# A change to a kernel

A Trainium2 kernel in raw Bass. Each change is traced through the code before it is run; then its result is given, and at the end why.

## The inputs

From the reference program:

~~~python
D_MODEL = 1024
BATCH = 1
SEQ = 512
DEPTH = 1
MOBA_HEADS = 8
MOBA_HEAD_DIM = 64
MOBA_BLOCK = 256
MOBA_TOPK = 3
MOBA_Q_CHUNK = 16
MOBA_WIDTH = MOBA_HEADS * MOBA_HEAD_DIM
DIFF_HEADS = 4
DIFF_HEAD_DIM = 64
DIFF_Q_BLOCK = 128
DIFF_WIDTH = DIFF_HEADS * 2 * DIFF_HEAD_DIM
N_BRANCHES = 2
IN_COLS = 3 * MOBA_WIDTH + 3 * DIFF_WIDTH + N_BRANCHES * D_MODEL
D_FF = -(-8 * D_MODEL // (3 * 256)) * 256
NORM_EPS = 1e-6
SUBLN_EPS = 1e-5
ALIBI_MAX_BIAS = 8.0
NEG = -1e30
GLA_HEADS = 4
GLA_DK = 64
GLA_DV = 128
GLA_GATE_RANK = 16
GLA_GATE_TAU = 16.0
GLA_CHUNK = 64
GLA_QK = GLA_HEADS * GLA_DK
GLA_V = GLA_HEADS * GLA_DV
ATTN_HEADS = 8
ATTN_HEAD_DIM = 64
ATTN_DIM = ATTN_HEADS * ATTN_HEAD_DIM
DILATED_PAIRS = ((128, 1), (512, 4), (2048, 16))
ATTN_BLOCK = 128
MIX_WIDTH = GLA_V + ATTN_DIM
IN_SPLITS = (GLA_QK, GLA_QK, GLA_V, GLA_V, GLA_GATE_RANK, ATTN_DIM, ATTN_DIM, ATTN_DIM)
IN_WIDTH = sum(IN_SPLITS)
D_FF_2 = 2816
CONV_WIDTH = 3
N_MOD = 6
EPS = 1e-6
def setup_inputs(seed=0):
    out = dict(first_inputs(seed))
    for name, value in second_inputs(seed + 1).items():
        if name != "x":
            out[name + "_2"] = value
    return out
def setup_inputs(seed=0):
    import zlib
    import numpy as np
    out = dict(_drawn_inputs(seed))
    spreads = {}
    factors = {'lam_q1': 29.962,
     'b_ada_2': 3.995,
     'norm1_g_2': 8.0,
     'gla_w_gate_2': 2.951,
     'gla_b_gate_2': 40.913,
     'gla_norm_g_2': 8.0,
     'q_norm_g_2': 8.0,
     'k_norm_g_2': 8.0,
     'norm2_g_2': 8.0,
     'conv_b_2': 8.0}
    for name, (base, spread) in spreads.items():
        noise = np.random.default_rng([zlib.crc32(name.encode()), seed]).standard_normal(out[name].shape)
        drawn = base * np.exp(spread * noise) if base else spread * noise
        out[name] = __import__('jax').numpy.asarray(drawn.astype(out[name].dtype))
    for name, factor in factors.items():
        out[name] = (out[name] * factor).astype(out[name].dtype)
    return out
~~~

## The kernel

This version passes the check below. Parts that the changes do not touch are left out, as marked.

~~~python
from contextlib import ExitStack, contextmanager
import numpy as np
import concourse.bass as bass
from concourse import mybir
F32 = mybir.dt.float32
F32R = mybir.dt.float32r
I32 = mybir.dt.int32
ACT = mybir.ActivationFunctionType
ALU = mybir.AluOpType
P = 128
S = 512
NT = S // P
D = 1024
KD = D // P
FF = 2816
NF = FF // P
SLOTS = 3
KU = 8
# ... lines 19 to 34 left out
def slopes_table():
    moba, diff = slopes_first()
    dil = [2.0 ** (-(h + 1)) for h in range(8)]
    return [float(v) for v in moba] + [float(v) for v in np.repeat(diff, 2)] + dil
VEC_COLS = [("norm_mix_pre_g", 8), ("norm_mix_post_g", 8), ("norm_ffn_pre_g", 8), ("norm_ffn_post_g", 8),
            ("norm1_g_2", 8), ("norm2_g_2", 8), ("b_ada_2", 48), ("gla_b_gate_2", 2), ("diff_subln_g", 1),
            ("gla_norm_g_2", 1), ("c_2", 8), ("conv_b_2", 44), ("conv_w_2", 132), ("q_norm_g_2", 1), ("k_norm_g_2", 1)]
VEC_AT = {}
VECS = 0
# ... lines 44 to 53 stand in the diff
    def next(self, signal, ahead=0, times=1):
        unit, credit = signals[signal.name]
        key = (signal.name, ahead)
        self.n[key] = self.n.get(key, 0) + times
        value = self.n[key] - ahead + credit
        if self.loop is None:
            assert value > 0, f"below 1: {key}"
            return value * unit
        i, per, start = self.loop
        assert key in per, f"not in the loop: {key}"
        assert start[key] + times - ahead + credit > 0, f"starts below 1: {key}"
        return i * (per[key] * unit) + value * unit
    def skip(self, signal, times, ahead=0):
# ... lines 67 to 72 left out
    def repeat(self, times, counts):
        per = {((k[0].name, k[1]) if isinstance(k, tuple) else (k.name, 0)): v for k, v in counts.items()}
        start = {k: self.n.get(k, 0) for k in per}
        with self.eng.Fori(0, times) as i:
            self.loop = (i, per, start)
            yield i
            self.loop = None
        bad = {k: self.n.get(k, 0) - start[k] for k in per
               if self.n.get(k, 0) - start[k] != per[k]}
        assert not bad, f"waits in one iteration: {bad}"
        for k in per:
            self.n[k] = start[k] + per[k] * times
signals = {}
def build(nc, a, out):
    with ExitStack() as ctx:
# ... lines 88 to 100 left out
        def signal(name, unit=1, credit=0):
            sem = ctx.enter_context(nc.semaphore(name))
            signals[sem.name] = (unit, credit)
            return sem
# ... lines 105 to 114 left out
        modc = sb("modc", [48])
# ... lines 116 to 128 left out
        xT = sb("xT", [KD, S])
# ... lines 130 to 133 left out
        h_hi = sb("h_hi", [KD, S], F32R)
        h_lo = sb("h_lo", [KD, S], F32R)
        (oT,), _ = region(h_at, ("oT", [KD, S], F32))
        tmp_at = base[0]
        hbuf = sb("hbuf", [2, S])
        sq = sb("sq", [2, S])
        sqacc = sb("sqacc", [S])
        rstd = sb("rstd", [S])
        big_at = base[0]
        assert big_at + NF * S * 8 <= nc.sbuf_usable_end, (big_at, nc.sbuf_usable_end)
        (f_hi, f_lo), _ = region(big_at, ("f_hi", [NF, S], F32R), ("f_lo", [NF, S], F32R))
# ... lines 145 to 156 left out
        (sil, fbuf, cval, cgate), _ = region(tmp_at, ("sil", [S], F32), ("fbuf", [S], F32), ("cval", [S], F32),
                                             ("cgate", [S], F32))
# ... lines 159 to 176 left out
        bank = [ctx.enter_context(nc.psum_tensor(f"bank{i}", [P, S], F32)) for i in range(8)]
        G0, G1, S0, S1, T0, T1, O0, O1 = bank
        G, SB_, TB, OB = (G0, G1), (S0, S1), (T0, T1), (O0, O1)
# ... lines 180 to 185 left out
        split_ready = [signal(f"split_ready{s}", credit=1) for s in range(SLOTS)]
        unit_done = [signal(f"unit_done{s}", credit=1) for s in range(SLOTS)]
# ... lines 188 to 229 left out
        drained = [signal("drained0", credit=1), signal("drained1", credit=1)]
        drained_x = [signal("drained_x0", credit=1), signal("drained_x1", credit=1)]
        sq_g = [signal("sq_g0"), signal("sq_g1")]
        sq_used = [signal("sq_used0", credit=1), signal("sq_used1", credit=1)]
        silu_r = signal("silu_r", credit=1)
        gate_pre, gate_read, up_read = signal("gate_pre"), signal("gate_read", credit=1), signal("up_read", credit=1)
        x_sq_r = signal("x_sq_r")
        f_f32 = signal("f_f32", credit=1)
        f_hi_r = signal("f_hi_r")
# ... lines 239 to 245 stand in the diff
        z_copied = signal("z_copied")
        z_ln = signal("z_ln")
        gv_staged = signal("gv_staged")
# ... lines 249 to 267 left out
        def col(name, k=0):
            return cols[:, bass.ds(k + VEC_AT[name], 1)]
        block = ctx.enter_context(nc.Block())
        @block.gpsimd
        def _(pool):
            w = Waits(pool)
            step = signal("pool_step")
            def then(ins):
                ins.then_inc(step, 1)
                pool.wait_ge(step, w.next(step))
# ... lines 278 to 292 left out
            def ada_chunk(c, last=False):
                pool.wait_ge(ada_mm, w.next(ada_mm, ahead=1))
# ... lines 295 to 320 left out
        def _(sp):
            w = Waits(sp)
            def load(slot, src, k0=0, k1=KU):
                sp.wait_ge(split_ready[slot], w.next(split_ready[slot], ahead=1))
                sp.dma_start(raw[:, slot, k0:k1, :], src.rearrange("p (k c) -> p k c", c=P)).then_inc(raw_in[slot], 16)
            def tile(name, t, k0=0, k1=KU):
                return a[name][bass.ds(t, 1), :, k0 * P:k1 * P].rearrange("t p n -> (t p) n")
            sp.dma_start(cols[:, :], a["cols"]).then_inc(vec_in, 16)
            sp.dma_start(lamv[:, :, :], a["lam"]).then_inc(vec_in, 16)
            for k in range(0, KD, 2):
                sp.dma_start(xT[:, k:k + 2, :], a["x"][:, k:k + 2, :]).then_inc(x_in[k // 2], 16)
            per3 = {(split_ready[s], 1): 1 for s in range(3)}
# ... lines 333 to 335 left out
            per3 = {(split_ready[s], 1): 1 for s in range(3)}
# ... lines 337 to 342 left out
            def gate_round(c):
                load(0, tile("w_in", 24 + c))
                load(1, tile("w_in", 32 + c))
                load(2, tile("w_branch", c))
            gate_round(0)
            with w.repeat(7, per3) as c:
                gate_round(c + 1)
            def two_tiles(name):
# ... lines 351 to 385 stand in the diff
                sp.wait_ge(drained_x[k % 2], w.next(drained_x[k % 2]))
                sp.dma_start(out[:, k, :], xT[:, k, :]).then_inc(stored, 16)
            sp.wait_ge(stored, 16 * KD)
        @block.tensor
        def _(pe):
            w = Waits(pe)
            for free in (v_turned, ada_mm, *unit_done):
                pe.sem_inc(free, 1)
            def products(to, slot, hi, lo, k0=0, k1=KU, rhs0=0, K=KU, first=0, fresh=False, late=None):
                if k0 == 0:
                    pe.wait_ge(split_ready[slot], w.next(split_ready[slot]))
                for k in range(k0, k1):
                    if fresh:
                        pe.wait_ge(h_ready, w.next(h_ready))
                    if late and k == k1 - 1:
                        pe.wait_ge(late, w.next(late))
                    for n, (wt, act_) in enumerate(((w_hi, hi), (w_hi, lo), (w_lo, hi))):
                        last = pe.matmul(to[:, :], wt[:, slot, k, :], act_[:, rhs0 + k, :],
                                         start=(k == first and n == 0), stop=(k == K - 1 and n == 2))
                return last
            def unit(to, slot, hi, lo, k0=0, k1=KU, **kw):
                last = products(to, slot, hi, lo, k0, k1, **kw)
                if k1 == KU:
                    last.then_inc(unit_done[slot], 1)
            def sum_squares():
                w.skip(sq_g[0], 4)
                w.skip(sq_used[1], 4)
                pe.wait_ge(sq_used[0], w.next(sq_used[0], times=4))
                pe.matmul(S0[:, :], ones[:, :], sqacc[:, :], start=True, stop=False)
                pe.wait_ge(sq_g[1], w.next(sq_g[1], times=4))
                pe.matmul(S0[:, :], ones[:, :], sq[:, 1, :], start=False, stop=True).then_inc(ms_ready, 1)
            def sum_squares_by_tile():
                for k in range(KD):
                    pe.wait_ge(sq_g[k % 2], w.next(sq_g[k % 2]))
                    pe.matmul(S0[:, :], ones[:, :], sq[:, k % 2, :], start=(k == 0),
                              stop=(k == KD - 1)).then_inc(sq_used[k % 2] if k < KD - 1 else ms_ready, 1)
                for g in range(2):
                    w.skip(sq_used[g], 4)
            def two_units(to, slots, squares=False):
                for slot in slots:
                    pe.wait_ge(split_ready[slot], w.next(split_ready[slot]))
                for k in range(KU):
                    pe.wait_ge(h_ready, w.next(h_ready))
                    for g, slot in enumerate(slots):
                        for n, (wt, act_) in enumerate(((w_hi, h_hi), (w_hi, h_lo), (w_lo, h_hi))):
                            last = pe.matmul(to[g][:, :], wt[:, slot, k, :], act_[:, k, :],
                                             start=(k == 0 and n == 0), stop=(k == KU - 1 and n == 2))
                        if k == KU - 1:
                            last.then_inc(unit_done[slot], 1)
                    if squares:
                        pe.wait_ge(x_sq_r, w.next(x_sq_r))
                        last = pe.matmul(S0[:, :], ones[:, :], x_sq[:, k, :], start=(k == 0), stop=(k == KU - 1))
                        if k == KU - 1:
                            last.then_inc(ms_ready, 1)
# ... lines 440 to 459 left out
            def attention(kind, nxt):
# ... lines 461 to 516 left out
                if kind == "diff":
                    pe.wait_ge(y_f32, w.next(y_f32, ahead=1))
                pe.wait_ge(yt_tok, w.next(yt_tok, times=2))
# ... lines 520 to 539 left out
            pe.wait_ge(y_ready, w.next(y_ready, times=KD))
            def gates(first=False):
                pe.wait_ge(siga, w.next(siga, ahead=1))
                if first:
                    w.skip(sigb, 1, ahead=1)
                else:
                    unit(G0, 0, h_hi, h_lo)
                    pe.wait_ge(sigb, w.next(sigb, ahead=1))
                    unit(G1, 1, h_hi, h_lo)
                pe.wait_ge(m_f32, w.next(m_f32, ahead=1))
# ... lines 550 to 552 left out
            with w.repeat(7, {(siga, 1): 1, (sigb, 1): 1, (m_f32, 1): 1,
                              **{split_ready[s]: 1 for s in range(3)}}):
                gates()
            def two_tiles(hi, lo, read, times, late=None):
                def pair(late=None):
                    for s in range(2):
                        pe.wait_ge(read[s], w.next(read[s], ahead=1))
                        unit(G[s], s, hi, lo, late=None if s else late)
                if late:
                    pair(late)
# ... lines 563 to 581 stand in the diff
                with w.repeat(3, {**{split_ready[s]: 2 for s in range(3)}, (read[0], 1): 1, (read[1], 1): 1}):
                    pair()
            pe.wait_ge(m_ready, w.next(m_ready, times=KD - 1))
            pe.wait_ge(siga, w.next(siga, times=8))
            pe.wait_ge(sigb, w.next(sigb, times=8))
            two_tiles(m_hi, m_lo, drained, 3, late=m_ready)
            sum_squares()
            ffn(gate_read, up_read, True)
# ... lines 590 to 596 stand in the diff
                last = pe.matmul(TB[t][:, :], wgate[0:16, P * t:P * t + P], glr[0:16, :], start=True, stop=True)
            last.then_inc(z_done, 1)
            head_bank = (S0, S1, O0, O1)
# ... lines 600 to 606 stand in the diff
                    if h == 0:
                        pe.wait_ge(z_copied, w.next(z_copied, times=2))
                    if h >= 2:
# ... lines 610 to 626 left out
            pe.wait_ge(g_evac, w.next(g_evac, times=2))
            w.skip(k_staged, 8)
            project(0, 3, "dil")
            pe.wait_ge(gv_evac, w.next(gv_evac, times=2))
            pe.wait_ge(lev_read, w.next(lev_read, times=4))
# ... lines 632 to 637 left out
            pe.wait_ge(kb_evac, w.next(kb_evac, times=2))
# ... lines 639 to 686 left out
        def _(act):
# ... lines 688 to 690 left out
            def then(ins):
                ins.then_inc(act_step, 1)
                act.wait_ge(act_step, w.next(act_step))
            def split_hi(s, K=KU):
                act.wait_ge(raw_in[s], w.next(raw_in[s]))
                act.wait_ge(unit_done[s], w.next(unit_done[s], ahead=1))
                act.activation(w_hi[:, s, 0:K, :], raw[:, s, 0:K, :], ACT.Copy).then_inc(hi_ready[s], 1)
# ... lines 698 to 763 left out
            def attention(kind, nxt, i, tile):
# ... lines 765 to 790 left out
                act.activation(y_hi[:, bass.ds(tile, 1), :].rearrange("p a s -> p (a s)"), yf[:, :], ACT.Copy).then_inc(y_hi_r, 1)
# ... lines 792 to 806 left out
            def gates(c, last=False):
                act.wait_ge(unit_done[0], w.next(unit_done[0]))
                act.activation(sig[:, 0, :], G0[:, :], ACT.Sigmoid).then_inc(siga, 1)
                split_hi(0)
                act.wait_ge(unit_done[1], w.next(unit_done[1]))
                act.activation(sig[:, 1, :], G1[:, :], ACT.Sigmoid).then_inc(sigb, 1)
                split_hi(1)
                if not last:
                    split_hi(2)
                act.wait_ge(m_f32, w.next(m_f32))
                act.activation(m_hi[:, bass.ds(c, 1), :].rearrange("p a s -> p (a s)"), mbuf[:, :], ACT.Copy).then_inc(m_hi_r, 1)
            act.preload_act_table_set("sigmoid_and_others")
            with w.repeat(7, {unit_done[0]: 1, unit_done[1]: 1, m_f32: 1,
                              **{raw_in[s]: 1 for s in range(3)}, **{(unit_done[s], 1): 1 for s in range(3)}}) as c:
                gates(c)
            gates(7, last=True)
            act.preload_act_table_set("natural_log_exp_and_others")
            w.start(unit_done, "w_out")
            def out_tile(g, c):
                act.wait_ge(sq_used[g], w.next(sq_used[g], ahead=1))
                act.activation(sq[:, g, :], G[g][:, :], ACT.Square).then_inc(sq_g[g], 1)
                act.activation(oT[:, bass.ds(c, 1), :].rearrange("p a s -> p (a s)"), G[g][:, :], ACT.Copy).then_inc(drained[g], 1)
            def x_tile(g, c):
# ... lines 830 to 840 stand in the diff
                    square(k, xT[:, k, :])
            inverse_rms()
            for k in range(KD):
# ... lines 844 to 899 stand in the diff
                    act.activation(gq[:, n, :], src, ACT.Copy, scale=0.125).then_inc(g_evac, 1)
                elif n < 4:
                    act.activation(gk[:, n - 2, :], src, ACT.Copy).then_inc(g_evac, 1)
                elif n < 8:
                    if n >= 5:
                        act.wait_ge(gv_turned, w.next(gv_turned))
                    else:
                        act.wait_ge(b_ready, w.next(b_ready, times=2))
# ... lines 908 to 910 left out
                else:
                    act.activation(gres[:, n - 8, :], src, ACT.Copy).then_inc(g_evac, 1)
                split_hi(s)
                if n == 0:
                    act.wait_ge(z_done, w.next(z_done))
                    for t in range(2):
                        z, l = zs[t]
                        act.activation(z[:, :], TB[t][:, :], ACT.Identity, bias=col("gla_b_gate_2", t)).then_inc(z_copied, 1)
                    act.wait_ge(z_copied, w.next(z_copied, times=2))
# ... lines 920 to 928 left out
            act.wait_ge(g_evac, w.next(g_evac, times=13))
            act.activation(gres[:, :, :], gres[:, :, :], ACT.Silu).then_inc(gres_r, 1)
            act.preload_act_table_set("natural_log_exp_and_others")
            def chunk_hi(c):
                act.wait_ge(gy_f32, w.next(gy_f32))
                act.activation(y_hi[:, 0:4, P * c:P * c + P], gyf[:, :].rearrange("p (h q) -> p h q", q=P),
                               ACT.Copy).then_inc(gy_hi, 1)
# ... lines 936 to 950 left out
            split_hi(1)
            chunk_hi(NCH - 1)
            stage_v()
            split_hi(2)
            qk_inverse_rms(1)
            w.skip(t_done, 16)
            with w.repeat(3, {**common, **staging, t_done: 4, qk_ms: 2, act_step: 4}) as i:
                attention("dil", "dil", 0, i + 4)
# ... lines 959 to 990 stand in the diff
            w = Waits(dve)
            for free in (q_taken, k_taken, y_f32, m_f32, *sq_used, f_f32, conv_gd, conv_vd, *drained_x, ada_out, gate_read, up_read,
                         y_ready, m_ready, f_ready, *split_ready, gy_ready):
                dve.sem_inc(free, 1)
            for free in (s_read, yt_tok, h_ready, x_ready):
                dve.sem_inc(free, 2)
            dve.sem_inc(lev_read, 4)
            def then(ins):
                ins.then_inc(dve_step, 1)
                dve.wait_ge(dve_step, w.next(dve_step))
            def at_k(t, k):
                return t[:, bass.ds(k, 1), :].rearrange("p a s -> p (a s)")
            def split_lo(s, K=KU):
                dve.wait_ge(hi_ready[s], w.next(hi_ready[s]))
                dve.tensor_tensor(w_lo[:, s, 0:K, :], raw[:, s, 0:K, :], w_hi[:, s, 0:K, :].bitcast(F32),
                                  ALU.subtract).then_inc(split_ready[s], 1)
# ... lines 1007 to 1010 left out
            def skip_last_square():
                w.skip(sq_g[1], 1)
                w.skip(sq_used[1], 1)
            def add_squares(k):
                dve.wait_ge(sq_g[k % 2], w.next(sq_g[k % 2]))
                dve.tensor_tensor(sqacc[:, :], sqacc[:, :], sq[:, k % 2, :], ALU.add).then_inc(sq_used[k % 2], 1)
                dve.wait_ge(sq_used[k % 2], w.next(sq_used[k % 2]))
            def norm_apply(gain):
                dve.wait_ge(rstd_ready, w.next(rstd_ready))
                def lo(k):
                    dve.wait_ge(n_hi, w.next(n_hi))
                    dve.tensor_tensor(h_lo[:, k, :], hbuf[:, k % 2, :], h_hi[:, k, :].bitcast(F32),
                                      ALU.subtract).then_inc(h_ready, 1)
                for k in range(KD):
                    dve.wait_ge(h_ready, w.next(h_ready, ahead=2))
                    ins = dve.scalar_tensor_tensor(out=hbuf[:, k % 2, :], in0=xT[:, k, :], scalar=gain(k),
                                                   in1=rstd[:, :], op0=ALU.mult, op1=ALU.mult)
                    ins.then_inc(n_f32, 1)
# ... lines 1029 to 1031 left out
            def modulated_lo():
                dve.wait_ge(rstd_ready, w.next(rstd_ready))
                def lo(k):
                    dve.wait_ge(n_hi, w.next(n_hi))
                    dve.tensor_tensor(h_lo[:, k, :], hbuf[:, k % 2, :], h_hi[:, k, :].bitcast(F32),
                                      ALU.subtract).then_inc(h_ready, 1)
                for k in range(KD):
                    dve.wait_ge(h_ready, w.next(h_ready, ahead=2))
                    dve.tensor_tensor(hbuf[:, k % 2, :], xT[:, k, :], rstd[:, :], ALU.mult).then_inc(xr_ready, 1)
                    if k >= 1:
                        lo(k - 1)
                lo(KD - 1)
            def clear_sum():
                then(dve.memset(sqacc[:, :], 0.0))
            def post_norm(gain, then_scaled=None):
                dve.wait_ge(rstd_ready, w.next(rstd_ready))
                def lo(k):
                    dve.wait_ge(n_hi, w.next(n_hi))
                    dve.scalar_tensor_tensor(out=h_lo[:, k, :], in0=xT[:, k, :], scalar=then_scaled(k),
                                             in1=h_hi[:, k, :].bitcast(F32), op0=ALU.mult, op1=ALU.subtract).then_inc(h_ready, 1)
                def scaled(k):
                    dve.wait_ge(x_ready, w.next(x_ready, ahead=2))
                    dve.scalar_tensor_tensor(out=hbuf[:, k % 2, :], in0=oT[:, k, :], scalar=gain(k),
                                             in1=rstd[:, :], op0=ALU.mult, op1=ALU.mult).then_inc(dve_step, 1)
                scaled(0)
                for k in range(KD):
                    if k < KD - 1:
                        scaled(k + 1)
                    dve.wait_ge(dve_step, w.next(dve_step))
                    dve.tensor_tensor(xT[:, k, :], xT[:, k, :], hbuf[:, k % 2, :], ALU.add).then_inc(x_ready, 1)
                    if then_scaled and k >= 1:
                        lo(k - 1)
                if then_scaled:
                    lo(KD - 1)
                    w.skip(h_ready, KD, ahead=2)
                else:
                    skip_squares()
# ... lines 1069 to 1120 left out
            def attention(kind, nxt, rnd, tile):
# ... lines 1122 to 1171 left out
                dve.wait_ge(y_ready, w.next(y_ready, ahead=1))
                if kind == "diff":
                    ins = dve.tensor_scalar(yf[:, :], T1[:, :], subg[:, :], None, ALU.mult)
                else:
                    ins = dve.tensor_copy(yf[:, :], T1[:, :])
                ins.then_inc(y_f32, 1)
# ... lines 1178 to 1181 left out
                dve.tensor_tensor(at_k(y_lo, tile), yf[:, :], at_k(y_hi, tile).bitcast(F32), ALU.subtract).then_inc(y_ready, 1)
# ... lines 1183 to 1193 left out
            def gates(c, last=False):
# ... lines 1195 to 1199 left out
                dve.wait_ge(m_ready, w.next(m_ready, ahead=1))
# ... lines 1201 to 1207 left out
                dve.tensor_tensor(at_k(m_lo, c), mbuf[:, :], at_k(m_hi, c).bitcast(F32), ALU.subtract).then_inc(m_ready, 1)
            with w.repeat(7, {**staging, siga: 1, sigb: 1, unit_done[2]: 1, dve_step: 2, m_f32: 1, (m_ready, 1): 1, m_hi_r: 1,
                              }) as c:
                gates(c)
            gates(7, last=True)
            dve.wait_ge(ada_out, w.next(ada_out, times=8))
            for n, name in enumerate(("norm1_g_2", "norm2_g_2")):
                then(dve.tensor_scalar(mod_a[:, n, :], modc[:, 24 * n + 8:24 * n + 16], 1.0, None, ALU.add))
                then(dve.tensor_tensor(mod_a[:, n, :], mod_a[:, n, :], cols[:, VEC_AT[name]:VEC_AT[name] + 8], ALU.mult))
# ... lines 1217 to 1222 stand in the diff
                    split_lo(g)
# ... lines 1224 to 1286 stand in the diff
                dve.wait_ge(z_ln, w.next(z_ln))
                then(dve.scalar_tensor_tensor(out=l[:, :], in0=z[:, :], scalar=0.0, in1=l[:, :], op0=ALU.min, op1=ALU.subtract))
                for c in range(NCH):
# ... lines 1290 to 1292 left out
            dve.wait_ge(b_ready, w.next(b_ready, times=2))
# ... lines 1294 to 1306 left out
            def level_arg(n):
                e = lev[:, n % 2, :, :]
                if n == 8:
                    b4 = gb[:, :, :].rearrange("p t (c s) -> p (t c) s", s=P)
                    dve.tensor_tensor(e.rearrange("p t (c s) -> p (t c) s", s=P), b4[:, :, P - 1:P].broadcast_to([P, 2 * NCH, P]),
                                      b4, ALU.subtract).then_inc(lev_arg, 1)
# ... lines 1313 to 1317 left out
                dve.tensor_tensor(e1, b1, ref, ALU.subtract).then_inc(lev_arg, 1)
# ... lines 1319 to 1330 left out
            def level_pick(n):
                for h in range(4):
                    dve.wait_ge(lev_read, w.next(lev_read, ahead=4))
                    dve.wait_ge(lev_done, w.next(lev_done))
                    dve.copy_predicated(gacc[:, h, :].rearrange("p (c s) -> p c s", s=P),
                                        masks[:, n:n + 1, :].broadcast_to([P, NCH, P]),
                                        (S0, S1, O0, O1)[h][:, :].rearrange("p (c s) -> p c s", s=P)).then_inc(lev_read, 1)
# ... lines 1338 to 1344 stand in the diff
                    dve.wait_ge(gv_turned, w.next(gv_turned))
                    dve.tensor_copy(gvt[:, :, P * h:P * h + P], TB[h % 2][:, :].rearrange("p (c s) -> p c s", s=P)).then_inc(gv_evac, 1)
                level_pick(n - 4)
                level_mul(n - 3)
            split_lo(1)
            split_lo(2)
# ... lines 1351 to 1354 left out
            dve.wait_ge(dec_exp, w.next(dec_exp, times=2))
# ... lines 1356 to 1360 left out
            def chunk_lo(c):
                dve.wait_ge(gy_hi, w.next(gy_hi))
                dve.tensor_tensor(y_lo[:, 0:4, P * c:P * c + P], gyf[:, :].rearrange("p (h q) -> p h q", q=P),
                                  y_hi[:, 0:4, P * c:P * c + P].bitcast(F32), ALU.subtract).then_inc(gy_ready, 1)
            def chunk_gate(c):
                dve.wait_ge(gy_done, w.next(gy_done))
                dve.wait_ge(gy_ready, w.next(gy_ready, ahead=1))
# ... lines 1368 to 1371 left out
            for c in range(NCH):
# ... lines 1373 to 1385 left out
                for h in range(4):
                    last = dve.tensor_scalar(gon[:, P * h:P * h + P], OB[c % 2][:, P * h:P * h + P], grs[:, c % 2, h:h + 1],
# ... lines 1388 to 1390 left out
            for s in range(3):
                split_lo(s)
            w.skip(a_ready, 16)
            with w.repeat(3, {**common, **staging, a_ready: 8, qk_rs[0]: 1, qk_rs[1]: 1}) as i:
                attention("dil", "dil", i + 8, i + 4)
            clear_sum()
            attention("dil", None, 11, 7)
            def add_to_x(mod, s):
                def each(g, c):
                    dve.wait_ge(unit_done[g if s is None else s], w.next(unit_done[g if s is None else s]))
                    dve.scalar_tensor_tensor(out=at_k(xT, c), in0=G[g][:, :], scalar=modc[:, bass.ds(c + mod, 1)],
                                             in1=at_k(xT, c), op0=ALU.mult, op1=ALU.add).then_inc(drained_x[g], 1)
# ... lines 1403 to 1408 stand in the diff
                    split_lo(g)
                    add_squares(g)
            update(0, 6)
# ... lines 1412 to 1419 stand in the diff
                                              in1=to[:, 2:S], op0=ALU.mult, op1=ALU.add))
# ... lines 1421 to 1440 stand in the diff
    k, n = m.shape
    return np.ascontiguousarray(m.reshape(k // P, P, n // width, width).transpose(2, 1, 0, 3).reshape(n // width, P, -1))
def kernel(**inputs):
    import concourse.bacc as bacc
    from concourse.bass_utils import run_bass_kernel_spmd
    x = {k: np.asarray(v) for k, v in inputs.items()}
    arrays = {name: column_tiles(x[name][0]) for name in
              ("w_in", "w_out", "w_gate", "w_up", "w_down", "w_out_2", "w_up_2", "w_down_2")}
# ... lines 1449 to 1451 left out
    arrays["w_in_2"] = column_tiles(np.concatenate([w2[:, 0:1536], w2[:, 1536:1664], w2[:, 1552:3088]], axis=1))
# ... lines 1453 to 1474 left out
~~~

## The check

Each version is built for the chip and then run in the instruction-level simulator with its race detector on. The run must end, and the outputs must be finite and agree with the reference within bounds. A version can fail by a data race, a semaphore race, a deadlock, NaN or inf, wrong values, a read of memory that it has not written, or a refusal by the build. The simulator fills memory that was never written with NaN and refuses most reads of bytes that still belong to an earlier tile.

## Change 1, to the kernel above

~~~diff
--- before.py
+++ after.py
@@ -44,10 +44,13 @@
 for _name, _cols in VEC_COLS:
     VEC_AT[_name] = VECS
     VECS += _cols
-PHASES = [("attention", 8, 8, 8), ("gates", 8, 8, 8), ("w_out", 4, 4, 0), ("ffn", NF, NF, 0), ("down", 8, 8, 8),
-          ("gla", 4, 4, 5), ("dilated", 4, 4, 4), ("w_out_2", 4, 4, 0), ("ffn_2", NF, NF, 0), ("down_2", 8, 8, 8)]
+PHASES = [("attention", 8, 8, 8), ("gates", 8, 8, 8), ("w_out", 4, 4, 0), ("ffn", NF, NF - 1, 1), ("down", 8, 8, 8),
+          ("gla", 4, 5, 4), ("dilated", 4, 4, 4), ("w_out_2", 4, 4, 0), ("ffn_2", NF, NF - 1, 1), ("down_2", 8, 8, 8)]
 UNITS_BEFORE = {name: [sum(p[1 + s] for p in PHASES[:n]) for s in range(SLOTS)]
                 for n, (name, *_) in enumerate(PHASES)}
+DOWN = (1, 0, 2)
+def gla_slot(n):
+    return -n % SLOTS
 class Waits:
     def __init__(self, eng):
         self.eng, self.n, self.loop = eng, {}, None
@@ -239,7 +242,7 @@
         f_ready = signal("f_ready", credit=1)
         conv_g, conv_v = signal("conv_g"), signal("conv_v")
         conv_gd, conv_vd = signal("conv_gd", credit=1), signal("conv_vd", credit=1)
-        conv_first = signal("conv_first")
+        conv_first, conv_up = signal("conv_first"), signal("conv_up")
         wg_in = signal("wg_in", 16)
         g_evac = signal("g_evac")
         z_done = signal("z_done")
@@ -351,35 +354,40 @@
                 with w.repeat(4, {(split_ready[0], 1): 1, (split_ready[1], 1): 1}) as c:
                     for s in range(2):
                         load(s, tile(name, c * 2 + s))
-            def ffn_rounds(gate, up, up0):
-                with w.repeat(NF, {(split_ready[0], 1): 1, (split_ready[1], 1): 1}) as j:
-                    load(0, tile(gate, j))
-                    load(1, tile(up, up0 + j))
             def down_unit(name, c, s):
                 k0, k1 = s * KU, min(NF, s * KU + KU)
                 load(s, tile(name, c, k0, k1), 0, k1 - k0)
-            def down_rounds(name, first=0):
-                with w.repeat(KD - first, per3) as c:
-                    for s in range(3):
-                        down_unit(name, c + first, s)
+            def ffn_rounds(gate, up, up0, down):
+                load(0, tile(gate, 0))
+                load(1, tile(up, up0 + 1))
+                down_unit(down, 0, 2)
+                with w.repeat(NF - 2, {(split_ready[0], 1): 1, (split_ready[1], 1): 1}) as j:
+                    load(0, tile(gate, j + 1))
+                    load(1, tile(up, j + (up0 + 2)))
+                load(0, tile(gate, NF - 1))
+            def down_rounds(name):
+                down_unit(name, 0, 1)
+                down_unit(name, 0, 0)
+                with w.repeat(KD - 1, per3) as c:
+                    for s in DOWN:
+                        down_unit(name, c + 1, s)
+            load(2, tile("w_up", 0))
             two_tiles("w_out")
-            ffn_rounds("w_gate", "w_up", 0)
+            ffn_rounds("w_gate", "w_up", 0, "w_down")
             down_rounds("w_down")
-            load(2, tile("w_in_2", 12))
+            load(1, tile("w_in_2", 12))
             load(0, tile("w_in_2", 0))
-            load(1, tile("w_in_2", 1))
+            load(2, tile("w_in_2", 1))
             sp.wait_ge(m2_free, w.next(m2_free))
             sp.dma_start(wgate[0:16, :], a["gla_w_gate"]).then_inc(wg_in, 16)
             for n in range(2, 12):
-                load(n % 3, tile("w_in_2", n))
+                load(gla_slot(n), tile("w_in_2", n))
             with w.repeat(4, per3) as i:
                 qkv_round("w_in_2", 13, i)
-            down_unit("w_down_2", 0, 2)
+            load(2, tile("w_up_2", NF))
             two_tiles("w_out_2")
-            ffn_rounds("w_up_2", "w_up_2", NF)
-            down_unit("w_down_2", 0, 0)
-            down_unit("w_down_2", 0, 1)
-            down_rounds("w_down_2", 1)
+            ffn_rounds("w_up_2", "w_up_2", NF, "w_down_2")
+            down_rounds("w_down_2")
             for g in range(2):
                 w.skip(drained_x[g], 4)
             for k in range(KD):
@@ -563,19 +571,19 @@
                 with w.repeat(times, {**{split_ready[s]: 1 for s in range(2)}, (read[0], 1): 1, (read[1], 1): 1}):
                     pair()
             def ffn(read0, read1, squares):
-                two_units((T0, T1), (0, 1), squares)
+                two_units((T0, T1), (0, 2), squares)
                 with w.repeat(NF - 1, {**{split_ready[s]: 1 for s in range(2)}, (read0, 1): 1, (read1, 1): 1}):
+                    pe.wait_ge(read1, w.next(read1, ahead=1))
+                    unit(G1, 1, h_hi, h_lo)
                     pe.wait_ge(read0, w.next(read0, ahead=1))
                     unit(G0, 0, h_hi, h_lo)
-                    pe.wait_ge(read1, w.next(read1, ahead=1))
-                    unit(G1, 1, h_hi, h_lo)
             def down(read):
                 pe.wait_ge(f_ready, w.next(f_ready, times=NF - 1))
                 def pair(late=None):
                     for g in range(2):
                         pe.wait_ge(read[g], w.next(read[g], ahead=1))
-                        unit(G[g], 0, f_hi, f_lo, K=NF)
-                        unit(G[g], 1, f_hi, f_lo, rhs0=8, K=NF, first=-1)
+                        unit(G[g], 1, f_hi, f_lo, rhs0=8, K=NF)
+                        unit(G[g], 0, f_hi, f_lo, K=NF, first=-1)
                         products(G[g], 2, f_hi, f_lo, 0, 6, rhs0=16, K=6, first=-1,
                                  late=None if g else late).then_inc(unit_done[2], 1)
                 pair(f_ready)
@@ -590,7 +598,7 @@
             down(drained)
             sum_squares()
             sum_squares_by_tile()
-            two_units((S1, G1), (2, 0))
+            two_units((S1, G1), (1, 0))
             pe.wait_ge(g_evac, w.next(g_evac))
             pe.wait_ge(wg_in, w.next(wg_in))
             for t in range(2):
@@ -600,7 +608,7 @@
             for n in range(1, 12):
                 if n >= 2:
                     pe.wait_ge(g_evac, w.next(g_evac))
-                unit(G[(n + 1) % 2], n % 3, h_hi, h_lo)
+                unit(G[(n + 1) % 2], gla_slot(n), h_hi, h_lo)
                 if n >= 5 and n < 9:
                     h = n - 5
                     pe.wait_ge(gv_staged, w.next(gv_staged))
@@ -830,11 +838,17 @@
                 act.wait_ge(drained_x[g], w.next(drained_x[g]))
                 square(g, xT[:, bass.ds(c, 1), :].rearrange("p a s -> p (a s)"))
             two = {**{raw_in[s]: 1 for s in range(2)}, **{(unit_done[s], 1): 1 for s in range(2)}}
-            with w.repeat(4, {**two, unit_done[0]: 1, unit_done[1]: 1, (sq_used[0], 1): 1, (sq_used[1], 1): 1}) as c:
+            split_hi(2)
+            with w.repeat(3, {**two, unit_done[0]: 1, unit_done[1]: 1, (sq_used[0], 1): 1, (sq_used[1], 1): 1}) as c:
                 for g in range(2):
                     act.wait_ge(unit_done[g], w.next(unit_done[g]))
                     out_tile(g, c * 2 + g)
                     split_hi(g)
+            act.wait_ge(unit_done[0], w.next(unit_done[0]))
+            out_tile(0, 6)
+            split_hi(0)
+            act.wait_ge(unit_done[1], w.next(unit_done[1]))
+            out_tile(1, 7)
             def new_x_squares():
                 for k in range(KD):
                     act.wait_ge(x_ready, w.next(x_ready))
@@ -844,56 +858,58 @@
                 act.wait_ge(x_ready, w.next(x_ready))
                 act.activation(h_hi[:, k, :], xT[:, k, :], ACT.Identity, scale=col("norm_ffn_pre_g", k)).then_inc(n_hi, 1)
                 act.activation(x_sq[:, k, :], xT[:, k, :], ACT.Square).then_inc(x_sq_r, 1)
+                if k == 3:
+                    split_hi(1)
             inverse_rms(buffered=False)
             act.preload_act_table_set("silu_and_others")
             def gated(j, gate):
+                if gate is gate_read:
+                    split_hi(1)
                 split_hi(0)
                 act.wait_ge(gate, w.next(gate))
                 act.activation(sil[:, :], cgate[:, :], ACT.Silu).then_inc(silu_r, 1)
-                split_hi(1)
                 act.wait_ge(f_f32, w.next(f_f32))
                 act.activation(f_hi[:, bass.ds(j, 1), :].rearrange("p a s -> p (a s)"), fbuf[:, :], ACT.Copy).then_inc(f_hi_r, 1)
             gated(0, gate_pre)
             with w.repeat(NF - 1, {**two, gate_read: 1, f_f32: 1}) as j:
                 gated(j + 1, gate_read)
             w.start(unit_done, "down")
-            def down(each, last_splits):
+            def down(each):
                 split_hi(2, K=6)
                 per = {**{raw_in[s]: 2 for s in range(3)}, **{(unit_done[s], 1): 2 for s in range(3)}, unit_done[2]: 2,
                        (sq_used[0], 1): 1, (sq_used[1], 1): 1}
                 with w.repeat(3, per) as c:
                     for g in range(2):
-                        for s in range(3):
+                        for s in DOWN:
                             if s == 2:
                                 act.wait_ge(unit_done[2], w.next(unit_done[2]))
                                 each(g, c * 2 + g)
                             split_hi(s, K=(6 if s == 2 else KU))
                 for g in range(2):
-                    for s in range(3):
+                    for s in DOWN:
                         if s == 2:
                             act.wait_ge(unit_done[2], w.next(unit_done[2]))
                             each(g, 6 + g)
-                        if g == 0:
+                        if s < 2 or g == 0:
                             split_hi(s, K=(6 if s == 2 else KU))
-                for s in last_splits:
-                    split_hi(s)
             act.preload_act_table_set("natural_log_exp_and_others")
-            down(out_tile, (2, 0, 1))
+            down(out_tile)
             inverse_rms()
+            split_hi(2)
             new_x_squares()
             inverse_rms()
             modulated_hi(lambda k: mod_a[:, 0, k:k + 1], lambda k: modc[:, k:k + 1])
             w.start(unit_done, "gla")
-            act.wait_ge(unit_done[2], w.next(unit_done[2]))
+            act.wait_ge(unit_done[1], w.next(unit_done[1]))
             act.activation(glr[0:16, :], S1[0:16, :], ACT.Copy).then_inc(g_evac, 1)
-            split_hi(2)
+            split_hi(1)
             zs = ((gz, gl), (gvs, gyf))
             def level_exp(n):
                 act.wait_ge(lev_arg, w.next(lev_arg))
                 e = lev[:, n % 2, :, :]
                 act.activation(e, e, ACT.Exp, scale=1.0 / GLA_TAU).then_inc(lev_exp, 1)
             for n in range(12):
-                s = n % 3
+                s = gla_slot(n)
                 act.wait_ge(unit_done[s], w.next(unit_done[s]))
                 src = G[(n + 1) % 2][:, :]
                 if n < 2:
@@ -959,32 +975,39 @@
             attention("dil", None, 0, 7)
             w.start(unit_done, "ffn_2")
             two_x = {**two, (sq_used[0], 1): 1, (sq_used[1], 1): 1, drained_x[0]: 1, drained_x[1]: 1}
-            with w.repeat(4, two_x) as c:
+            split_hi(2)
+            with w.repeat(3, two_x) as c:
                 for g in range(2):
                     split_hi(g)
                     x_tile(g, c * 2 + g)
+            split_hi(0)
+            x_tile(0, 6)
+            x_tile(1, 7)
             inverse_rms()
+            split_hi(1)
             modulated_hi(lambda k: mod_a[:, 1, k:k + 1], lambda k: modc[:, 24 + k:25 + k])
             def conv_tap(t, bank_, to, ready):
                 act.activation(to[:, :], bank_[:, :], ACT.Identity, scale=col("conv_w_2", t + 88),
                                bias=col("conv_b_2", t)).then_inc(ready, 1)
             act.preload_act_table_set("silu_and_others")
-            def conv_round(j, gate, up, free):
+            def conv_round(j, gate, up, done, free):
+                act.wait_ge(unit_done[done], w.next(unit_done[done]))
+                conv_tap(j + NF, up, cval, conv_v)
+                if done == 1:
+                    split_hi(1)
                 act.wait_ge(unit_done[0], w.next(unit_done[0]))
                 conv_tap(j, gate, cgate, conv_g)
                 split_hi(0)
                 act.wait_ge(free, w.next(free))
                 act.activation(sil[:, :], cgate[:, :], ACT.Silu).then_inc(silu_r, 1)
-                act.wait_ge(unit_done[1], w.next(unit_done[1]))
-                conv_tap(j + NF, up, cval, conv_v)
-                split_hi(1)
                 act.wait_ge(f_f32, w.next(f_f32))
                 act.activation(f_hi[:, bass.ds(j, 1), :].rearrange("p a s -> p (a s)"), fbuf[:, :], ACT.Copy).then_inc(f_hi_r, 1)
-            conv_round(0, T0, T1, conv_first)
+            conv_round(0, T0, T1, 2, conv_first)
             with w.repeat(NF - 1, {**two, unit_done[0]: 1, unit_done[1]: 1, conv_gd: 1, f_f32: 1}) as j:
-                conv_round(j + 1, G0, G1, conv_gd)
+                conv_round(j + 1, G0, G1, 1, conv_gd)
+            split_hi(2, K=6)
             with w.repeat(7, {**{raw_in[s]: 1 for s in range(3)}, **{(unit_done[s], 1): 1 for s in range(3)}}) as c:
-                for s in range(3):
+                for s in DOWN:
                     split_hi(s, K=(6 if s == 2 else KU))
         @block.vector
         def _(dve):
@@ -1217,6 +1240,7 @@
             two = {hi_ready[0]: 1, hi_ready[1]: 1}
             sums = {sq_g[0]: 1, sq_g[1]: 1, sq_used[0]: 1, sq_used[1]: 1}
             clear_sum()
+            split_lo(2)
             with w.repeat(3, {**two, **sums}):
                 for g in range(2):
                     add_squares(g)
@@ -1224,63 +1248,61 @@
             add_squares(0)
             skip_last_square()
             split_lo(0)
+            post_norm(lambda k: col("norm_mix_post_g", k), lambda k: col("norm_ffn_pre_g", k))
             split_lo(1)
-            post_norm(lambda k: col("norm_mix_post_g", k), lambda k: col("norm_ffn_pre_g", k))
             w.start(unit_done, "ffn")
             dve.wait_ge(rstd_ready, w.next(rstd_ready))
-            def gated(j, gate, up, first=False):
-                dve.wait_ge(unit_done[0], w.next(unit_done[0]))
-                if first:
-                    dve.tensor_tensor(cgate[:, :], gate[:, :], rstd[:, :], ALU.mult).then_inc(gate_pre, 1)
-                else:
-                    dve.tensor_tensor(cgate[:, :], gate[:, :], rstd[:, :], ALU.mult).then_inc(gate_read, 1)
-                split_lo(0)
-                dve.wait_ge(unit_done[1], w.next(unit_done[1]))
-                ins = dve.tensor_tensor(cval[:, :], up[:, :], rstd[:, :], ALU.mult)
-                if first:
-                    then(ins)
-                else:
-                    ins.then_inc(up_read, 1)
-                    dve.wait_ge(up_read, w.next(up_read))
-                dve.wait_ge(silu_r, w.next(silu_r))
-                dve.wait_ge(f_ready, w.next(f_ready, ahead=1))
+            def finish_f(j):
                 dve.tensor_tensor(fbuf[:, :], cval[:, :], sil[:, :], ALU.mult).then_inc(f_f32, 1)
-                split_lo(1)
                 dve.wait_ge(f_f32, w.next(f_f32))
                 dve.wait_ge(f_hi_r, w.next(f_hi_r))
                 dve.tensor_tensor(at_k(f_lo, j), fbuf[:, :], at_k(f_hi, j).bitcast(F32), ALU.subtract).then_inc(f_ready, 1)
-            gated(0, T0, T1, first=True)
+            dve.wait_ge(unit_done[0], w.next(unit_done[0]))
+            dve.tensor_tensor(cgate[:, :], T0[:, :], rstd[:, :], ALU.mult).then_inc(gate_pre, 1)
+            dve.wait_ge(unit_done[2], w.next(unit_done[2]))
+            then(dve.tensor_tensor(cval[:, :], T1[:, :], rstd[:, :], ALU.mult))
+            split_lo(0)
+            dve.wait_ge(silu_r, w.next(silu_r))
+            dve.wait_ge(f_ready, w.next(f_ready, ahead=1))
+            finish_f(0)
             with w.repeat(NF - 1, {**two, silu_r: 1, unit_done[0]: 1, unit_done[1]: 1, up_read: 1, f_f32: 1,
                                    f_hi_r: 1, (f_ready, 1): 1}) as j:
-                gated(j + 1, G0, G1)
-            def down(each, more, last=None):
+                dve.wait_ge(unit_done[1], w.next(unit_done[1]))
+                dve.tensor_tensor(cval[:, :], G1[:, :], rstd[:, :], ALU.mult).then_inc(up_read, 1)
+                split_lo(1)
+                dve.wait_ge(unit_done[0], w.next(unit_done[0]))
+                dve.tensor_tensor(cgate[:, :], G0[:, :], rstd[:, :], ALU.mult).then_inc(gate_read, 1)
+                split_lo(0)
+                dve.wait_ge(up_read, w.next(up_read))
+                dve.wait_ge(silu_r, w.next(silu_r))
+                dve.wait_ge(f_ready, w.next(f_ready, ahead=1))
+                finish_f(j + 1)
+            def down(each, more, last=None, follows=False):
                 per = {**{hi_ready[s]: 2 for s in range(3)}, **more}
                 with w.repeat(3, per) as c:
                     for g in range(2):
-                        for s in range(3):
+                        for s in DOWN:
                             if s == 2:
                                 each(g, c * 2 + g)
                             split_lo(s, K=(6 if s == 2 else KU))
                 for g in range(2):
-                    for s in range(3):
+                    for s in DOWN:
                         if s == 2:
                             if g and last:
                                 last()
                             else:
                                 each(g, 6 + g)
-                        if g == 0:
+                        if g == 0 or follows and s < 2:
                             split_lo(s, K=(6 if s == 2 else KU))
             clear_sum()
             split_lo(2, K=6)
-            down(lambda g, c: add_squares(g), sums, skip_last_square)
-            for s in (2, 0, 1):
-                split_lo(s)
+            down(lambda g, c: add_squares(g), sums, skip_last_square, follows=True)
             post_norm(lambda k: col("norm_ffn_post_g", k))
+            split_lo(2)
             dve.memset(gacc[:, :, :], 0.0).then_inc(m2_free, 1)
             modulated_lo()
-            split_lo(2)
-            split_lo(0)
-            split_lo(1)
+            for n in (2, 3, 4):
+                split_lo(gla_slot(n))
             zs = ((gz, gl), (gvs, gyf))
             for t in range(2):
                 z, l = zs[t]
@@ -1338,7 +1360,7 @@
             dve.wait_ge(g_evac, w.next(g_evac, times=5))
             dve.sem_inc(lev_ready, 1)
             for n in range(4, 12):
-                split_lo((n + 1) % 3)
+                split_lo(gla_slot(n + 1))
                 level_arg(n - 3)
                 if 5 <= n < 9:
                     h = n - 5
@@ -1403,6 +1425,7 @@
                 return each
             w.start(unit_done, "w_out_2")
             update = add_to_x(16, None)
+            split_lo(2)
             with w.repeat(3, {**two, **sums, unit_done[0]: 1, unit_done[1]: 1}) as c:
                 for g in range(2):
                     update(g, c * 2 + g)
@@ -1412,8 +1435,8 @@
             split_lo(0)
             add_squares(0)
             update(1, 7)
+            modulated_lo()
             split_lo(1)
-            modulated_lo()
             def conv_taps(t, bank_, to, ready, done):
                 dve.wait_ge(ready, w.next(ready))
                 then(dve.scalar_tensor_tensor(out=to[:, 2:S], in0=bank_[:, 0:S - 2], scalar=col("conv_w_2", t),
@@ -1421,20 +1444,19 @@
                 dve.scalar_tensor_tensor(out=to[:, 1:S], in0=bank_[:, 0:S - 1], scalar=col("conv_w_2", t + 2 * NF),
                                          in1=to[:, 1:S], op0=ALU.mult, op1=ALU.add).then_inc(done, 1)
             def conv_gated(j, gate, up, free0, free1):
+                conv_taps(j + NF, up, cval, conv_v, free1)
+                if free1 is conv_vd:
+                    split_lo(1)
                 conv_taps(j, gate, cgate, conv_g, free0)
                 split_lo(0)
-                conv_taps(j + NF, up, cval, conv_v, free1)
                 dve.wait_ge(silu_r, w.next(silu_r))
-                dve.wait_ge(free1, w.next(free1, times=2 if free0 is free1 else 1))
+                dve.wait_ge(free1, w.next(free1))
                 dve.wait_ge(f_ready, w.next(f_ready, ahead=1))
-                dve.tensor_tensor(fbuf[:, :], cval[:, :], sil[:, :], ALU.mult).then_inc(f_f32, 1)
-                split_lo(1)
-                dve.wait_ge(f_f32, w.next(f_f32))
-                dve.wait_ge(f_hi_r, w.next(f_hi_r))
-                dve.tensor_tensor(at_k(f_lo, j), fbuf[:, :], at_k(f_hi, j).bitcast(F32), ALU.subtract).then_inc(f_ready, 1)
-            conv_gated(0, T0, T1, conv_first, conv_first)
+                finish_f(j)
+            conv_gated(0, T0, T1, conv_first, conv_up)
             with w.repeat(NF - 1, {**two, conv_g: 1, conv_v: 1, dve_step: 2, silu_r: 1, conv_vd: 1, f_f32: 1, f_hi_r: 1, (f_ready, 1): 1}) as j:
                 conv_gated(j + 1, G0, G1, conv_gd, conv_vd)
+            split_lo(2, K=6)
             w.start(unit_done, "down_2")
             down(add_to_x(40, 2), {unit_done[2]: 2})
 def column_tiles(m, width=P):
~~~

### Trace

1. The diff, in order.
- PHASES becomes ffn/ffn_2 (22, 21, 1) and gla (4, 5, 4). `DOWN = (1, 0, 2)` and `gla_slot(n) = -n % 3` are new.
- The semaphore `conv_up` is added.
- SP: `load(2, w_up 0)` comes first. `ffn_rounds` preloads the down tile into slot 2. `down_rounds` runs 1, 0, 2, and the gla loads are renumbered.
- PE: the first ffn pair uses slots (0, 2). The loop does G1 before G0. `down` does slot 1 before slot 0. The gla slots change.
- ACT and DVE: the splits and the ffn, conv and down rounds are reordered to suit.

2. Units per slot. The ffn loads put gates 0..21 in slot 0 (22), ups 1..21 in slot 1 (21) and up 0 in slot 2 (1). In gla, slot 0 takes n=0,3,6,9 (4), slot 2 takes n=1,4,7,10 (4), and slot 1 takes tile 12 and n=2,5,8,11 (5). Both rows equal PHASES.

3. Can `load(2, tile("w_up", 0))` stall SP ahead of `two_tiles("w_out")`? It waits on split_ready[2] for w_branch 7. ACT's matching `split_hi(2)` sits in `gates(6)`, before `gates(7)` needs w_out tile 0. The DVE half lies in left-out lines of `gates`. ACT's later `split_hi(2)` waits `unit_done[2]`, which covers PE's last branch unit, so w_hi slot 2 is not overwritten early.

4. The first ffn round. ACT splits up 1 at `if k == 3`, once SP has loaded it behind w_out tile 7's split. DVE does `split_lo(1)` after post_norm, so up 1 needs nothing from the ffn itself. PE's `two_units((T0, T1), (0, 2), ...)` increments unit_done[0] and unit_done[2]. DVE waits those two, with base 8+8+0 = 16 for slot 2 after `w.start(unit_done, "ffn")`. DVE's `split_lo(0)` for gate 1 needs ACT's `split_hi(0)`, which precedes the gate wait in `gated(0, gate_pre)`. No cycle forms.

5. The scratch buffers. Going by `region(tmp_at, ...)`, sil and fbuf appear to lie over hbuf, and cval and cgate over sq. DVE writes cgate only after `rstd_ready`, which follows PE's `ms_ready` and so its read of `sq[:, 1, :]`. In the loop, cgate is rewritten after silu_r of the previous round, and cval after `finish_f` has waited f_f32. ACT rewrites sil after f_f32. fbuf is guarded by f_hi_r and by f_ready with ahead=1. The RAW on cval is met by `dve.wait_ge(up_read, ...)`; with its credit the first wait is for 2, that is, the first read.

6. A middle round, j=5 (tile 6). DVE reads G1, splits slot 1, reads G0, splits slot 0, then finishes f. ACT's `gated` does split_hi(1), split_hi(0), then the silu. ACT's split_hi(1) waits for up 6's unit, which PE issues before gate 6. PE's next G1 write waits `read1` and its next G0 write waits `read0`, each for the previous read. The dictionary keys match: DVE has one wait each on hi_ready 0/1, unit_done 0/1, up_read, silu_r, f_f32, f_hi_r and f_ready. The middle trips run.

7. The last trip, j=20 (tile 21), and the handover to `down`. DVE's order is:
- `cval ... G1` (up 21), incrementing up_read;
- `split_lo(1)`, now the split of w_down(0,1), SP's `down_unit(name, 0, 1)`;
- wait unit_done[0], then `dve.tensor_tensor(cgate[:, :], G0[:, :], rstd[:, :], ALU.mult).then_inc(gate_read, 1)`;
- `split_lo(0)`, the split of w_down(0,0).

After gate 21's unit PE enters `down(drained)`. Its first write is `unit(G[g], 1, f_hi, f_lo, rhs0=8, K=NF)` with g=0, so bank G0 with start=True at k=0.

8. What makes that write follow DVE's read of G0? The waits before it are these.
- `pe.wait_ge(f_ready, w.next(f_ready, times=NF - 1))` counts 21 of 22, value 22 with the credit. The 21st increment comes from `finish_f(20)` in the trip before, ahead of tile 21's G0 read.
- `pe.wait_ge(read[g], w.next(read[g], ahead=1))` with read = drained is met by w_out's four drains of G0. It says nothing of `gate_read`.
- split_ready[1] comes from `split_lo(1)`, which DVE issues before it even waits unit_done[0] for gate 21.

PE's last gate_read wait, in its final loop trip with ahead=1, covers the reads of gates 1 to 20 only. No printed wait covers the 21st. The printed lines go from `ffn(gate_read, up_read, True)` straight to `down(drained)`.

9. The old order had this covered: the first unit of down used slot 0, whose split_ready[0] came from the split after the G0 read. Swapping the slots removed that implied order. The `late` wait on f_ready stands only before the last k of the slot 2 product, long after G0 has been started.

10. Is the overlap real or only formal? DVE begins its G0 read when unit_done[0] for gate 21 arrives, at the end of that PE unit. The split of slot 1 depends on up 21's unit, ahead of gate 21's 24 matmuls. If it ends in time, PE goes directly on to the down matmul into G0 while DVE reads the same bank and all four quadrants. Even on a slower schedule nothing orders the pair. The Trainium skill's PSUM page states that a TensorE write and a VectorE access to one bank and quadrant at once raise PSUM_COLLISION, without hardware arbitration.

11. The same in ffn_2. `conv_gated` reads G1, does `split_lo(1)`, and only then applies the G0 taps. `conv_round` on ACT likewise puts `split_hi(1)` before the gate tap. The down slot 1 unit can thus precede those G0 reads. PE's call for this phase is left out, but the first phase already decides.

12. The down accumulation itself: slot 1 starts the bank at f[8..15], slot 0 adds f[0..7] with first=-1, and slot 2 adds f[16..21] and stops at k=5. f_ready 21 covers f up to 20, and `late` covers f[21]. The arithmetic holds.

13. The remaining counts. ACT's down splits slots 0 and 1 eight times each: seven further down tiles and one gla tile, tile 12 in slot 1 and n=0 in slot 0. `split_hi(2)` then takes n=1. DVE's `follows=True` mirrors this. The gla splits then go 2, 3, 4 and `gla_slot(n + 1)`, matching ACT. No builder assertion or deadlock appears ahead of the finding.

14. Forecast: the G0 read of gate 21 by DVE and the first w_down matmul by PE are unordered on every schedule. The detector should meet this at the start of the first `down`, before any wrong values reach a comparison.

Verdict before the run: it fails with a data race (chance of passing: 4 in 100).

### Result

The version failed with a data race.

~~~text
PsumBankConflict: PSUM bank conflict (core 0): DVE READ(bank0) and the earlier PE WRITE(bank0) both use PSUM bank 0, partitions 0-31, and nothing orders them: the earlier instruction is PE instruction #2837 and engine DVE is only synchronized with PE instructions through #2834.
Prior Instruction I-1749 :  PE Matmult out=[dt.float32@bank0_set:[[512, 128], [1, 512]]] in=[dt.float32r@f_hi_82_set+4096:[[11264, 128], [1, 512]], dt.float32r@w_lo_74_set+1024:[[3072, 128], [1, 128]]] start_tensor_calc=False stop_tensor_calc=False tile_size=(128, 128) tile_position=(0, 0) 
Current Instruction I-5650 : DVE TensorTensor wait:S[unit_done0]>=R[DVE_tmp_5647] out=[dt.float32@cgate_111_set:[[512, 128], [1, 512]]] in=[dt.float32@bank0_set:[[512, 128], [1, 512]], dt.float32@rstd_81_set:[[512, 128], [1, 512]]] op=AluOpType.mult  update:S[gate_read]++1
~~~

## Trying a fix

Step 8 found it: PE #2837 is down's third slot-1 matmul into bank 0; DVE I-5650 reads gate 21 there, synchronized only through #2834. PE must wait for that read. Separately, ffn_2's bare slot-2 splits are surplus: 42 loads, 43 splits; the attention likely splits w_up_2.

~~~diff
--- before.py
+++ after.py
@@ -578,4 +578,5 @@
                     pe.wait_ge(read0, w.next(read0, ahead=1))
                     unit(G0, 0, h_hi, h_lo)
+                pe.wait_ge(read0, w.next(read0, ahead=1))
             def down(read):
                 pe.wait_ge(f_ready, w.next(f_ready, times=NF - 1))
@@ -976,5 +977,4 @@
             w.start(unit_done, "ffn_2")
             two_x = {**two, (sq_used[0], 1): 1, (sq_used[1], 1): 1, drained_x[0]: 1, drained_x[1]: 1}
-            split_hi(2)
             with w.repeat(3, two_x) as c:
                 for g in range(2):
@@ -1426,5 +1426,4 @@
             w.start(unit_done, "w_out_2")
             update = add_to_x(16, None)
-            split_lo(2)
             with w.repeat(3, {**two, **sums, unit_done[0]: 1, unit_done[1]: 1}) as c:
                 for g in range(2):
~~~

After 21 trips the added wait asks for 22: the credit plus all 21 gate_read increments. DVE can reach the last without down, so no cycle forms. The same line likely serves conv_gd, whose increment follows both engines' G0 reads. Without the surplus pair, slot 2 has 42 loads and 42 splits, assuming the old version balanced; otherwise w_up_2 stays unsplit and PE deadlocks. That left-out split in the attention is the main risk. Chance of passing: 82 in 100.

The patched version passed the check.

The pass confirms that the G0 read of gate 21 now precedes `down`'s first write; the patched version was not run on a chip. The patch cures the race and gives up only the overlap of that read with `down`'s opening matmuls. That the same line guards ffn_2 rests on its left-out call. Dropping two split lines of the change rests on a guess at left-out splits; the pass fits it, but no run tested it alone.

## Why change 1 failed

The rule is on the Trainium skill's PSUM page: two engines on one bank and quadrant must be kept apart by a semaphore, because the hardware does not arbitrate. A wait orders only what its producer had finished or had itself waited for when it signalled, and DVE's `split_lo(1)` now stands before the G0 read. Before the change the first split awaited was `split_lo(0)`, behind that read on DVE's queue.

A chip could go wrong too (not run): gate values can be replaced by down products, and overlap raises PSUM_COLLISION.

The trace in hindsight. Steps 7 and 8 decided it and hold: 21 of 22 f_ready increments and 20 gate reads are covered. Step 9 is right about the old order, but its sentence that swapping the slots removed it is too narrow. In the old `gated`, `split_lo(1)` also stood behind the G0 read, so the swap in `down` alone would have kept the order. It took the swap together with the new order of the round, which puts `split_lo(1)` ahead of that read. Step 5 rests on the partly unseen `base`; steps 3 and 11 leaned on left-out lines.

Step 11's ffn_2 case is not named by the message. The patched version's wait stands in the shared `ffn`, so it covers that case if the left-out call passes `conv_gd`.

Step 13 missed a likely later fault, which no run showed. In the old kernel the phases w_out_2 to down_2 had 8 slot 2 loads and 7 printed splits on each of ACT and DVE, so one split is likely left out. The failing version has 9 loads and 9 printed splits, one too many with the left-out one. ACT's extra `split_hi(2)` would then wait for a w_down_2 tile that SP loads only after w_out_2, whose printed splits on ACT stand behind it. The patched version drops both surplus lines.

To carry over. When the order of weight slots, or of the reads and splits in a round, changes ahead of a phase boundary, check which wait used to cover the last read of each PSUM bank, and whether the next phase's first matmul into that bank still waits on that read or on work ordered after it.
